# A change to a kernel

A Trainium2 kernel in raw Bass. Each change is traced through the code before it is run; then its result is given, and at the end why.

## The inputs

From the reference program:

~~~python
D_MODEL = 1024
BATCH = 1
SEQ = 256
DEPTH = 2
N_META = 16
N_A_LAYERS = DEPTH // 2
N_B_LAYERS = DEPTH - N_A_LAYERS
POOL_WINDOWS = (2, 4, 8, 16)
N_POOL_GROUPS = len(POOL_WINDOWS)
POOL_GROUP_DIM = D_MODEL // N_POOL_GROUPS
HEAD_DIM = 64
N_Q_HEADS = D_MODEL // HEAD_DIM
N_KV_HEADS = max(1, N_Q_HEADS // 8)
GROUP = N_Q_HEADS // N_KV_HEADS
ATTN_DIM = N_Q_HEADS * HEAD_DIM
KV_DIM = N_KV_HEADS * HEAD_DIM
WINDOW = 128
BLOCK = 128
N_BUCKETS = 32
MAX_DISTANCE = 128
D_FF = (((8 * D_MODEL + 2) // 3 + 255) // 256) * 256
EPS = 1e-6
PAD_FRONT = (-N_META) % BLOCK
DEPTH_2 = 1
CHUNK = 64
P_DIM = 256
SB_HEAD_DIM = 64
SB_WIDTH = 3 * D_MODEL // 8
SB_HEADS = SB_WIDTH // SB_HEAD_DIM
SB_QBLOCK = 128
ML_HEADS = 4
ML_WIDTH = 3 * D_MODEL // 8
ML_HEAD_DIM = ML_WIDTH // ML_HEADS
CONV_K = 4
SGU_WIDTH = D_MODEL - SB_WIDTH - ML_WIDTH
SGU_GROUPS = 4
SGU_GROUP_DIM = SGU_WIDTH // SGU_GROUPS
SGU_BLOCK = 128
N_GROUPS = 4
EXPERTS_PER_GROUP = 8
TOP_K = 2
MOE_BLOCK = 512
def setup_inputs(seed=0):
    out = dict(first_inputs(seed))
    for name, value in second_inputs(seed + 1).items():
        if name != "x":
            out[name + "_2"] = value
    return out
def setup_inputs(seed=0):
    import zlib
    import numpy as np
    out = dict(_drawn_inputs(seed))
    spreads = {}
    factors = {'b_k': 8.0,
     'b_q': 3.921,
     'sinks': 8.0,
     'conv_b_2': 8.0,
     'igate_b_2': 64.0,
     'mnorm_g_2': 5.521,
     'sb_out_g_2': 3.532,
     'sgu_ln_g_2': 4.418,
     'sgu_ln_b_2': 21.963,
     'sgu_b_2': 5.511,
     'sgu_out_g_2': 4.475,
     'norm2_g_2': 2.727,
     'router_gb_2': 5.296,
     'router_eb_2': 8.0,
     'ple_norm_g_2': 64.0}
    for name, (base, spread) in spreads.items():
        noise = np.random.default_rng([zlib.crc32(name.encode()), seed]).standard_normal(out[name].shape)
        drawn = base * np.exp(spread * noise) if base else spread * noise
        out[name] = __import__('jax').numpy.asarray(drawn.astype(out[name].dtype))
    for name, factor in factors.items():
        out[name] = (out[name] * factor).astype(out[name].dtype)
    return out
~~~

## The kernel

This version passes the check below. Parts that the changes do not touch are left out, as marked.

~~~python
import numpy as np
import concourse.bass as bass
from concourse import mybir
from contextlib import ExitStack
F32 = mybir.dt.float32
F32R = mybir.dt.float32r
BF16 = mybir.dt.bfloat16
I32 = mybir.dt.int32
ACT = mybir.ActivationFunctionType
ALU = mybir.AluOpType
AX = mybir.AxisListType
P = 128
D = 1024
KD = D // P
N_META = 16
SEQ = 256
T = N_META + SEQ
NB = SEQ // P
FF = 2816
NF = FF // P
WINDOWS = (2, 4, 8, 16)
PADT = max(WINDOWS)
NH = 16
HD = 64
# ... lines 25 to 31 left out
ML_D = 96
SG = 4
SG_D = 64
SG_W = SG * SG_D
# ... lines 36 to 49 stand in the diff
STREAM = [("w_pool", 1, 2048), ("w_gu0", NF // 2, 4096), ("w_dn0", KD, FF),
          ("w_q", 2, 4096), ("w_o", 2, 4096), ("w_gu1", NF // 2, 4096), ("w_dn1", KD, FF),
          ("w_z", 7, 4096), ("w_out", 4, 2304), ("w_ple", 2, 4096)]
FIRST = {}
# ... lines 54 to 60 left out
FIRST_PIECE = {_name: NUMBER[_name, 0] for _name, _ in SPLIT}
# ... lines 62 to 106 left out
Z_BANKS = 3
SB_FIRST = 6
Z_TOKENS = ("va", "vab", "vb", "uc", "vc")
Z_COUNT = sum(len(x) for x in Z_OUT)
# ... lines 111 to 116 stand in the diff
    with ctx:
        def sb(name, shape, dt=F32, within=None):
            return (within or ctx).enter_context(nc.sbuf_tensor(name, shape, dt))
        sems = {}
        def sem(name):
            if name not in sems:
# ... lines 123 to 129 stand in the diff
                sb(f"tile_{x}", [P, 2 * PIECE], F32, turn)
                third.append(sb(f"third_{x}", [P, PIECE], F32R, turn))
# ... lines 132 to 149 left out
        ones = sb("ones", [P, P])
        nones = sb("nones", [P, P])
        iota = sb("iota", [P, 2 * P])
        ranks = sb("ranks", [P, NE + ROUNDS])
        small = sb("small", [P, 420])
# ... lines 155 to 176 left out
        with ExitStack() as turn:
# ... lines 178 to 186 stand in the diff
            at = [0]
            def take(*shape):
                n = 1
                for s in shape:
                    n *= s
                v = work[:, at[0]:at[0] + n]
                at[0] += n
                assert at[0] <= 2 * NF * T
                if len(shape) == 2:
                    v = v.rearrange("p (a b) -> p a b", b=shape[1])
                if len(shape) == 3:
                    v = v.rearrange("p (a b c) -> p a b c", b=shape[1], c=shape[2])
                return v
            return take
        key_bias, query_bias = small[:, 400:401], small[:, 401:409]
        take = carve()
        hp = take(KD, PADT + T)
# ... lines 204 to 206 left out
        take = carve()
# ... lines 208 to 216 left out
        take = carve()
# ... lines 218 to 231 left out
        zpre = [ring[:, s, 4096:4096 + 4 * (SEQ + 3)].rearrange("p (a b) -> p a b", b=SEQ + 3)
                for s in range(2)]
        gt = ring[:, 2, 4096:4096 + 7 * SEQ].rearrange("p (a b) -> p a b", b=SEQ)
        take = carve()
        take(moe_room)
        wproj = take(2560)
        ppT = take(KD, SEQ)
        combx = take(SEQ)
        spread = take(4, SEQ)
        sgate = take(FE)
        he = take(FE)
        heT = take(FE // P, P)
        rscr = take(700)
# ... lines 245 to 250 stand in the diff
        diag = wproj[:, 0:8 * P].rearrange("p (a b) -> p a b", b=P)
        xb = [xb_even, wproj[:, 0:KD * 2 * P].rearrange("p (a b) -> p a b", b=2 * P)]
        def V(name, i=0, rows=P):
            return vec[0:rows, VCOL[name] + i:VCOL[name] + i + 1]
        def R(name, n, at=0):
# ... lines 256 to 258 left out
        ident = C("ident")
        def tile_at(t):
            return t % SLOTS, t // SLOTS
        def ring_steps(eng, name, body, first=0, last=None):
# ... lines 263 to 289 left out
        def busiest(eng, b):
            return eng.value_load(route_i[0:1, b:b + 1], min_val=0, max_val=SEQ)
# ... lines 292 to 300 left out
        BUFFER, BEFORE = {}, {}
        latest, turn_of = {}, 0
        for part in SPLIT:
# ... lines 304 to 313 left out
        def buffer_free(eng, name, i, j):
# ... lines 315 to 318 left out
            else:
                done, count = piece_done(*BEFORE[name, i * 2 + j])
            eng.wait_ge(sem(done), count)
        class Chain:
            def __init__(self, eng, name):
                self.eng, self.sem, self.n = eng, sem(name), 0
            def __call__(self, ins):
                self.n += 1
                ins.then_inc(self.sem, 1)
# ... lines 328 to 334 stand in the diff
            def step(self, what):
                def after(ins):
# ... lines 337 to 342 stand in the diff
            sp_.dma_start(hs[:, :, :], a["hT"]).then_inc(sem("hs_loaded"), 16)
            sp_.dma_start(vec[:, :], a["vec"]).then_inc(sem("consts_loaded"), 16)
            sp_.dma_start(cst[:, :], a["cst"]).then_inc(sem("consts_loaded"), 16)
            def by_heads(name, slot, i):
                done = sem(f"tile_ready{slot}")
# ... lines 348 to 403 left out
            sp_.wait_ge(sem("dn_psum"), 2 * KD)
            skew = bass.AP(bias_rows.tensor, 0, [[1, P], [3 * P, NH], [1, SEQ]])
            sp_.dma_start(brev, skew).then_inc(sem("bias_ready"), 16)
# ... lines 407 to 432 stand in the diff
                   .then_inc(sem(f"tile_ready{slot}"), 16)
            for c in range(KD):
                sp_.wait_ge(sem("out_ready"), c + 1)
                sp_.dma_start(out[:, c, :], mix[:, c, 0:SEQ]).then_inc(sem("out_stored"), 16)
            sp_.wait_ge(sem("out_stored"), 16 * KD)
# ... lines 438 to 444 stand in the diff
                while w < WINDOWS[g]:
# ... lines 446 to 455 left out
                eng.tensor_tensor(p[:, :, 0:PADT], fix, h[:, :, 0:PADT], ALU.subtract).then_inc(sem(done), 1)
        def residual_add(eng, k, cols, c):
# ... lines 458 to 466 stand in the diff
                pool.wait_ge(sem("sq_ready"), SQ0[name] + 2 * q + 2)
                pool.tensor_tensor(even, even, odd, ALU.add).then_inc(sem("sq_paired"), 1)
        def ffn_pool(pool, l, n):
            with pool.Fori(0, NF // 2) as i:
                for j in range(2):
# ... lines 472 to 480 left out
                    pool.tensor_tensor(actl[:, bass.ds(f, 1), 0:n], mix[:, 6 + j:7 + j, 0:n],
                                       acth[:, bass.ds(f, 1), 0:n].bitcast(F32), ALU.subtract)\
# ... lines 483 to 489 stand in the diff
                ins = eng.scalar_tensor_tensor(dst, src[:, k:k + SEQ], V("conv_w", 4 * j + k, ML_D), dst, ALU.mult, ALU.add)
                if k < 3:
                    chain(ins)
            ins.then_inc(sem(done), 1)
# ... lines 494 to 534 stand in the diff
                pool.affine_select(out=v, in_=v, compare_op=ALU.is_gt, fill=0.0, base=0,
                                   pattern=[[0, 2], [1, P]], channel_multiplier=-1).then_inc(sem("sb_a"), 1)
            for h in range(ML_H):
                pool.wait_ge(sem("ml_exp"), 2 * h + 2)
                v = aw[:, h % 2, :].rearrange("p (a b) -> p a b", a=3)[:, 0:3:2, :]
                pool.affine_select(out=v, in_=v, compare_op=ALU.is_ge, fill=0.0, base=0,
                                   pattern=[[0, 2], [1, P]], channel_multiplier=-1).then_inc(sem("ml_d"), 1)
# ... lines 542 to 553 left out
        def square(act, name, c, src, n, rows=P, **kw):
# ... lines 555 to 682 left out
        def _(act):
# ... lines 684 to 691 left out
# ... lines 692 to 698 stand in the diff
# ... lines 699 to 896 left out
            for c in range(KD):
                act.wait_ge(sem("pp_psum"), c + 1)
                act.activation(ppT[:, c, :], ps[:, 6 + c % 2, 0:SEQ], ACT.Copy).then_inc(sem("pp_ready"), 1)
# ... lines 900 to 914 stand in the diff
                           .then_inc(sem("over_act"), 1)
                        over.wait("pe", "gu")
                        act.activation(sgate, ps[:, 4, 0:FE], ACT.Silu).then_inc(sem("over_act"), 1)
                        over.wait("pe", "het")
                        act.activation(heT.rearrange("p c n -> p (c n)"), ps[:, 4, 0:FE], ACT.Copy).then_inc(sem("over_act"), 1)
# ... lines 920 to 944 stand in the diff
            for c in range(KD):
                wait_hs(act, 5, c)
                act.activation(xh[:, c, :], hs[:, c, N_META:], ACT.Copy, scale=V("ple", c)).then_inc(sem("xh_ready"), 1)
# ... lines 948 to 1033 left out
        def _(pe):
# ... lines 1035 to 1048 left out
            def mm3(o, w, x, first, last, swap=False):
                (wh_, wl_), (xh_, xl_) = w, x
                for n, (p, q) in enumerate(((wh_, xh_), (wl_, xh_), (wh_, xl_))):
                    if swap:
# ... lines 1053 to 1059 stand in the diff
            pe.wait_ge(sem("tables_loaded"), 64)
            mm(ps[0:NH, 7, 0:P], relb[:, :], C("buckets", rows=32), start=True, stop=True).then_inc(sem("brow_psum"), 1)
# ... lines 1062 to 1194 left out
            for c in range(KD):
# ... lines 1196 to 1202 stand in the diff
                ins.then_inc(sem("sgu_psum"), 1)
# ... lines 1204 to 1365 left out
            def pick(out, c, select):
                at = slice(c * P, (c + 1) * P)
                for k in range(NB):
# ... lines 1369 to 1408 stand in the diff
                    for y in parts:
                        ins = mm(ps[:, c // 2, c % 2 * SEQ:(c % 2 + 1) * SEQ], y[:, c * P:(c + 1) * P], weights,
                                 start=False, stop=last and y is parts[-1], skip_group_check=True)
# ... lines 1412 to 1488 stand in the diff
            combine((yh, yl), places[(TEAMS - 1) % 2][:, :], True)
# ... lines 1490 to 1507 left out
        def post_apply(dve, k, norm, cols):
            n = cols.stop - cols.start
            dve.wait_ge(sem("r_ready"), NORM[norm] + 1)
# ... lines 1511 to 1518 stand in the diff
        def ffn_dve(dve, l, n, cols):
            gu, dn, pre, post = f"w_gu{l}", f"w_dn{l}", f"ffnpre{l}", f"ffnpost{l}"
            xa, xb = (xhT, xlT) if l == 0 else (xh, xl)
# ... lines 1522 to 1564 left out
        def routing(dve, chain):
# ... lines 1566 to 1589 left out
            key44 = key.rearrange("p b (g e) -> p b g e", e=EPG)
# ... lines 1591 to 1597 stand in the diff
            chain(dve.scalar_tensor_tensor(el, onehot(0), -3e38, el, ALU.mult, ALU.add))
# ... lines 1599 to 1618 left out
            before = ps[:, 5, 0:NB * NE].rearrange("p (b e) -> p b e", b=NB)
# ... lines 1620 to 1623 left out
            chain(dve.tensor_tensor(over, rank.unsqueeze(2).to_broadcast([P, 4, ROUNDS - 1]),
                                    ranks[:, NE:NE + ROUNDS - 1].unsqueeze(1).to_broadcast([P, 4, ROUNDS - 1]), ALU.is_ge))
# ... lines 1626 to 1637 stand in the diff
            for b in range(NB):
                ins = dve.tensor_scalar(out[:, b, :], slots, small[:, col + b:col + b + 1], None, ALU.is_equal)
            step(ins)
            for b in range(NB):
                ins = dve.scalar_tensor_tensor(out[:, b, :], slots, small[:, col + 2 + b:col + 3 + b],
                                               out[:, b, :].bitcast(F32), ALU.is_equal, ALU.add)
            return ins
        def weigh(dve, step, out, col, total):
            slot = small[:, col:col + 1]
            dve.scalar_tensor_tensor(out, spread[:, 0, :], slot, spread[:, 1, :], ALU.is_equal, ALU.mult)
            step(dve.scalar_tensor_tensor(spare, spread[:, 2, :], slot, spread[:, 3, :], ALU.is_equal, ALU.mult))
            return dve.scalar_tensor_tensor(out, out, 1.0, spare, ALU.mult, ALU.add, accum_out=small[:, total:total + 1])
        @block.vector
        def _(dve):
# ... lines 1652 to 1910 left out
            for c in range(KD):
# ... lines 1912 to 1914 left out
                dve.tensor_tensor(hs[:, c, N_META:], hs[:, c, N_META:], ps[:, c % 4, 0:SEQ], ALU.add)\
# ... lines 1916 to 1930 stand in the diff
                        over.wait("dve", "comb")
                        dve.tensor_scalar(small[:, 172:176], small[:, 172:176], float(-P), None, ALU.add)
                        dve.tensor_scalar(small[:, 177:178], small[:, 177:178], float(P), None, ALU.add)\
                           .then_inc(sem("over_dve"), 1)
                        over.wait("pe", "high gathered")
                        dve.tensor_copy(xbx[:, 4:8, :].rearrange("p a n -> p (a n)"), ps[:, 6, :]).then_inc(sem("over_dve"), 1)
                        over.wait("act", "sg")
                        dve.tensor_tensor(he, sgate, ps[:, 4, FE:2 * FE], ALU.mult).then_inc(sem("over_dve"), 1)
                        over.wait("pe", "down")
                        dve.tensor_copy(yx[:, 512:D], ps[:, 7, :]).then_inc(sem("over_dve"), 1)
# ... lines 1941 to 1957 stand in the diff
                chain(weigh(dve, chain, weighed, 176, 178))
# ... lines 1959 to 1985 stand in the diff
# ... lines 1986 to 2020 left out
    half = n // 2
# ... lines 2022 to 2037 left out
    def put(name, v, rows=P):
# ... lines 2039 to 2072 left out
        at = CCOL["invcnt"] + g * PADT
# ... lines 2074 to 2082 left out
        gu = x["w_gate_up"][l].reshape(KD, P, 2, NF // 2, 2, P)
# ... lines 2084 to 2093 left out
    at, part = 0, {}
    for name, n in (("qa", SB_W), ("ka", SB_W), ("va", SB_W), ("qb", 384), ("kb", 384), ("vb", 384), ("ob", 384),
                    ("i", ML_H), ("f", ML_H), ("uc", SG_W), ("vc", SG_W)):
        part[name] = w[:, at:at + n]
# ... lines 2098 to 2116 left out
    gu = _np.concatenate([x["w_gate_2"][0], x["w_up_2"][0]], axis=2)
    gu = gu.reshape(NE, KD, P, 512).transpose(0, 2, 1, 3).reshape(NE, P, 4096)
# ... lines 2119 to 2130 left out
~~~

## The check

Each version is built for the chip and then run in the instruction-level simulator with its race detector on. The run must end, and the outputs must be finite and agree with the reference within bounds. A version can fail by a data race, a semaphore race, a deadlock, NaN or inf, wrong values, a read of memory that it has not written, or a refusal by the build. The simulator fills memory that was never written with NaN and refuses most reads of bytes that still belong to an earlier tile. The race detector takes semaphore waits and drains, with what follows from them, as order. Queue order serves between TensorE's matmuls and transposes, except in the row-tile case below; on another engine it does not order a compute instruction's write after an earlier compute instruction's read, whatever the distance. It also counts as data races, when nothing orders them, two engines on one PSUM bank and 32-partition quadrant, reads included; two matmuls from different row tiles of one tiling mode into one bank and quadrant; and two Pool instructions in which different Q7 cores both read or both write the same 16 partitions, the cores being counted from each operand's start partition. A wait on an engine's compute instruction covers its earlier compute instructions. Most reads of SBUF or PSUM bytes last written under another tensor's name are refused, padding included.

## Change 1, to the kernel above

~~~diff
--- before.py
+++ after.py
@@ -36,14 +36,15 @@
 NE = 32
 NGRP = 4
 EPG = NE // NGRP
-FEW = 64
+FEW = 32
 TEAM = P // FEW
 TEAMS = NE // TEAM
 ROUNDS = SEQ // FEW
 FE = 256
 CHUNK = 4096
-CHUNKS = 3
-GU_CHUNKS = 2
+CHUNKS = 6
+GU_CHUNKS = 4
+PARTS = 4
 SLOTS = 3
 SLOT = 6144
 PIECE = 2048
@@ -111,6 +112,7 @@
 GATE_AT = [(0, ML_H + ML_D), (ML_H, ML_D), (ML_H + ML_D, ML_H + ML_D), (2 * ML_H + ML_D, ML_D)]
 OVER = {"pe": ["low gathered", "high gathered", "gu", "het", "down", "done"], "act": ["xb", "sg", "heT", "y"],
         "dve": ["firsts", "select", "seconds", "comb", "moved", "xb", "he", "y"]}
+SECOND = {"pe": ["gu", "het", "down", "done"], "act": ["sg", "heT", "y"], "dve": ["slot", "parts", "comb", "he", "y"]}
 def bass_two_blocks(nc, a, out):
     bias_rows = nc.dram_tensor("bias_rows", (NH, 3 * P), F32, kind="Internal").ap()
     ctx = ExitStack()
@@ -123,7 +125,7 @@
                 sems[name] = ctx.enter_context(nc.semaphore(name))
             return sems[name]
         with ExitStack() as turn:
-            wring = sb("wring", [P, 2 * CHUNKS, CHUNK], F32, turn)
+            wring = sb("wring", [P, CHUNKS, CHUNK], F32, turn)
         with ExitStack() as turn:
             third = []
             for x in "hl":
@@ -178,9 +180,9 @@
             yh = sb("yh", [P, D], F32R, turn)
             yl = sb("yl", [P, D], F32R, turn)
             places = [sb(f"places{i}", [P, SEQ], F32R, turn) for i in range(2)]
-            psel = [sb(f"psel{i}", [P, NB, 2 * P], F32R, turn) for i in range(2)]
+            psel = sb("psel", [P, NB, 2 * P], F32R, turn)
             pselx = sb("pselx", [P, NB, P], F32R, turn)
-            moe_room = 2 * D + 2 * SEQ + 4 * NB * P + NB * P
+            moe_room = 2 * D + 2 * SEQ + 3 * NB * P
         work = sb("work", [P, 2 * NF * T])
         ps = ctx.enter_context(nc.psum_tensor("ps", [P, 8, 512], F32))
         def carve():
@@ -245,6 +247,9 @@
         weighed = take(SEQ)
         spare = take(SEQ)
         zero = take(SEQ)
+        sgate2 = take(FE)
+        he2 = wproj[:, 2048:2048 + FE]
+        heT2 = take(FE // P, P)
         mixed = mix[:, :, :].rearrange("p a b -> p (a b)")
         xbx = mixed[:, 0:KD * P].rearrange("p (a b) -> p a b", b=P)
         yx = mixed[:, KD * P:KD * P + D]
@@ -328,7 +333,7 @@
                 self.eng.wait_ge(self.sem, self.n)
         class Over:
             def __init__(self, eng, turn, b):
-                self.eng, self.turn, self.before = eng, turn, b * (ROUNDS - 1)
+                self.eng, self.turn, self.before = eng, turn, b * (ROUNDS - 2)
             def wait(self, who, what):
                 n = len(OVER[who])
                 self.eng.wait_ge(sem("over_" + who), self.turn * n + (self.before * n + OVER[who].index(what) + 1))
@@ -337,6 +342,8 @@
                     ins.then_inc(sem("over_dve"), 1)
                     self.wait("dve", what)
                 return after
+        def second(eng, who, what, b):
+            eng.wait_ge(sem("second_" + who), b * len(SECOND[who]) + SECOND[who].index(what) + 1)
         block = ctx.enter_context(nc.Block())
         @block.sync
         def _(sp_):
@@ -407,26 +414,25 @@
             for name in ("w_o", "w_gu1", "w_dn1", "w_z", "w_out"):
                 stream(name)
             def experts(b, c):
-                slot = b % 2 * CHUNKS + c
-                if b >= 2:
-                    sp_.wait_ge(sem("chunk_used"), (b - 2) * CHUNKS + c + 1)
+                if b:
+                    sp_.wait_ge(sem("chunk_used"), (b - 1) * CHUNKS + c + 1)
                 team = slice(b * TEAM, (b + 1) * TEAM)
-                src = a["w_eg"][team, :, c * 2048:(c + 1) * 2048] if c < GU_CHUNKS else a["w_ed"][team, :, :]
-                sp_.dma_start(wring[:, slot, :].rearrange("p (e n) -> p e n", e=TEAM), src.rearrange("e p n -> p e n"))\
-                   .then_inc(sem(f"chunk{slot}"), 16)
+                name, at = ("w_eg", c * D) if c < GU_CHUNKS else ("w_ed", (c - GU_CHUNKS) * D)
+                sp_.dma_start(wring[:, c, :].rearrange("p (e n) -> p e n", e=TEAM),
+                              a[name][team, :, at:at + D].rearrange("e p n -> p e n")).then_inc(sem(f"chunk{c}"), 16)
             sp_.wait_ge(sem("y_split"), 9)
             sp_.dma_start(wproj, a["w_proj"].rearrange("a p n -> p (a n)")).then_inc(sem("proj_loaded"), 16)
             for slot, i in ((0, 1), (1, 2), (2, 2), (3, 3)):
                 done, count = tile_done("w_out", i)
                 sp_.wait_ge(sem(done), count)
-                experts(slot // CHUNKS, slot % CHUNKS)
+                experts(0, slot)
             sp_.wait_ge(sem("wout_psum"), KD)
             for slot in (4, 5):
-                experts(1, slot - CHUNKS)
-            for b in range(2, TEAMS):
+                experts(0, slot)
+            for b in range(1, TEAMS):
                 for c in range(CHUNKS):
                     experts(b, c)
-            for i, count in ((0, (TEAMS - 2) * CHUNKS + 1), (1, (TEAMS - 1) * CHUNKS)):
+            for i, count in ((0, (TEAMS - 1) * CHUNKS + 1), (1, (TEAMS - 1) * CHUNKS + 3)):
                 sp_.wait_ge(sem("chunk_used"), count)
                 slot, _ = tile_at(FIRST["w_ple"] + i)
                 sp_.dma_start(ring[:, slot, 0:4096], a["w_ple"][i:i + 1, :, :].rearrange("a p n -> p (a n)"))\
@@ -438,7 +444,7 @@
         def pool_groups(eng, chain, groups, done):
             for g in groups:
                 eng.wait_ge(sem("h_ready"), 2 * g + 2)
-                eng.wait_ge(sem("hp_padded"), 1)
+                eng.wait_ge(sem("filled"), 3)
                 if g == groups[0]:
                     eng.wait_ge(sem("consts_loaded"), 32)
                 cur, lo, w, k = hp[:, 2 * g:2 * g + 2, :], 0, 1, 0
@@ -458,9 +464,6 @@
             n = cols.stop - cols.start
             eng.wait_ge(sem("delta_ready"), k * KD + c + 1)
             eng.tensor_tensor(hs[:, c, cols], hs[:, c, cols], mix[:, c, 0:n], ALU.add).then_inc(hs_add(c), 1)
-        def odd_adds(pool, k, cols):
-            for c in range(1, KD, 2):
-                residual_add(pool, k, cols, c)
         def pair_squares(pool, name, n):
             for q in range(PAIRS):
                 even, odd = (square_at(name, 2 * q + i)[:, 0:n] for i in range(2))
@@ -483,7 +486,7 @@
                         .then_inc(sem("act_split"), 1)
         def conv(eng, chain, j, done):
             eng.wait_ge(sem("z_evac"), z_done("conv", j))
-            eng.wait_ge(sem("zpre_padded"), 2)
+            eng.wait_ge(sem("tables_made"), 5)
             src, dst = zpre[j // ML_H][0:ML_D, j % ML_H, :], cv[0:ML_D, j, :]
             chain(eng.tensor_scalar(dst, src[:, 0:SEQ], V("conv_w", 4 * j, ML_D), V("conv_b", j, ML_D), ALU.mult, ALU.add))
             for k in range(1, 4):
@@ -494,41 +497,37 @@
         @block.gpsimd
         def _(pool):
             chain = Chain(pool, "pool_chain")
-            pool.memset(ones[:, :], 1.0).then_inc(sem("ones_ready"), 1)
-            pool.memset(nones[:, :], -1.0).then_inc(sem("ones_ready"), 1)
-            pool.memset(hp[:, :, 0:PADT], 0.0).then_inc(sem("hp_padded"), 1)
+            pool.memset(ones[:, :], 1.0).then_inc(sem("filled"), 1)
+            pool.memset(nones[:, :], -1.0).then_inc(sem("filled"), 1)
+            pool.memset(hp[:, :, 0:PADT], 0.0).then_inc(sem("filled"), 1)
             pool.memset(brow[0:NH, :], NEG).then_inc(sem("brow_ready"), 1)
             whole = mix[:, 0:2, :].rearrange("p a b -> p (a b)").bitcast(I32)
-            pool.iota(whole[:, 0:2 * P], pattern=[[ROUNDS * P, 2], [1, P]], base=0, channel_multiplier=0)
+            pool.iota(whole[:, 0:2 * P], pattern=[[1, 2 * P]], base=0, channel_multiplier=0)
             first = 2 * P
             pool.iota(whole[:, first:first + NE], pattern=[[ROUNDS * P, TEAMS], [FEW, TEAM]], base=0, channel_multiplier=0)
             first += NE
             pool.iota(whole[:, first:first + ROUNDS - 1], pattern=[[FEW, ROUNDS - 1]], base=FEW, channel_multiplier=0)
             first += ROUNDS - 1
             chain(pool.iota(whole[:, first:first + 1], pattern=[[0, 1]], base=0, channel_multiplier=1))
-            pool.tensor_copy(iota[:, :], whole[:, 0:2 * P]).then_inc(sem("iota_ready"), 1)
-            pool.tensor_copy(ranks[:, :], whole[:, 2 * P:2 * P + NE + ROUNDS]).then_inc(sem("iota_ready"), 1)
+            pool.tensor_copy(iota[:, :], whole[:, 0:2 * P]).then_inc(sem("tables_made"), 1)
+            pool.tensor_copy(ranks[:, :], whole[:, 2 * P:2 * P + NE + ROUNDS]).then_inc(sem("tables_made"), 1)
             pool.wait_ge(sem("consts_loaded"), 32)
             pool.wait_ge(sem("tables_loaded"), 64)
             pool.tensor_tensor(sgw[:, :, :], sgw[:, :, :], C("sgumask").unsqueeze(1).to_broadcast([P, SG, P]), ALU.mult)\
-                .then_inc(sem("sgw_masked"), 1)
+                .then_inc(sem("tables_made"), 1)
             pool_groups(pool, chain, (0, 1), "p_pool")
             pair_squares(pool, "mixpost0", T)
-            odd_adds(pool, 0, slice(0, T))
             pair_squares(pool, "ffnpre0", T)
             pool.wait_ge(sem("bias_out"), 16)
             ffn_pool(pool, 0, T)
             pair_squares(pool, "ffnpost0", T)
-            odd_adds(pool, 1, slice(0, T))
             pair_squares(pool, "mixpost1", SEQ)
-            odd_adds(pool, 2, slice(N_META, T))
             pair_squares(pool, "ffnpre1", SEQ)
             ffn_pool(pool, 1, SEQ)
             pair_squares(pool, "ffnpost1", SEQ)
-            odd_adds(pool, 3, slice(N_META, T))
             pool.wait_ge(sem("z_psum"), len(Z_OUT[0]))
             for s in range(2):
-                pool.memset(zpre[s][0:ML_D, :, 0:3], 0.0).then_inc(sem("zpre_padded"), 1)
+                pool.memset(zpre[s][0:ML_D, :, 0:3], 0.0).then_inc(sem("tables_made"), 1)
             for i in range(SB_H):
                 pool.wait_ge(sem("sb_exp"), i + 1)
                 v = aw[:, i % 2, :].rearrange("p (a b) -> p a b", a=3)[:, 0:3:2, :]
@@ -692,7 +691,7 @@
             act.wait_ge(sem("brow_psum"), 1)
             act.wait_ge(sem("brow_ready"), 1)
             act.activation(brow[0:NH, P:2 * P], ps[0:NH, 7, 0:P], ACT.Copy).then_inc(sem("brow_ready"), 1)
-            act.wait_ge(sem("iota_ready"), 2)
+            act.wait_ge(sem("tables_made"), 2)
             for c in range(KD):
                 act.wait_ge(sem("mix_psum"), c + 1)
                 act.activation(mix[:, c, :], ps[:, c % 4, 0:T], ACT.Copy, scale=V("pool_scale", c))\
@@ -900,15 +899,14 @@
             act.wait_ge(sem("route_d"), 1)
             act.activation(small[:, 180:182], small[:, 180:182], ACT.Exp).then_inc(sem("route_exp"), 1)
             act.preload_act_table_set("silu_and_others")
-            def gathered(n):
-                act.wait_ge(sem("gathered"), 2 * n + 1)
-                first = n % 2 * 4
-                act.activation(xb[n // 2 % 2][:, first:first + 2, :].rearrange("p a n -> p (a n)"), ps[:, 5, :], ACT.Copy)\
-                   .then_inc(sem("xb_ready"), 1)
-            def extra(b):
-                count = busiest(act, b)
-                with act.If(count > FEW):
-                    with act.Fori(0, ROUNDS - 1) as r:
+            def gathered(b):
+                for part in range(0, PARTS, 2):
+                    act.wait_ge(sem("gathered"), PARTS * b + part + 1)
+                    act.activation(xb[b % 2][:, 2 * part:2 * part + 2, :].rearrange("p a n -> p (a n)"), ps[:, 5, :], ACT.Copy)\
+                       .then_inc(sem("xb_ready"), 1)
+            def extra(b, count):
+                with act.If(count > 2 * FEW):
+                    with act.Fori(0, ROUNDS - 2) as r:
                         over = Over(act, r, b)
                         over.wait("pe", "low gathered")
                         act.activation(xbx[:, 0:4, :].rearrange("p a n -> p (a n)"), ps[:, 5, :], ACT.Copy)\
@@ -920,25 +918,41 @@
                         over.wait("pe", "down")
                         act.activation(yx[:, 0:512], ps[:, 6, :], ACT.Copy).then_inc(sem("over_act"), 1)
                 with act.Else():
-                    act.sem_inc(sem("over_act"), len(OVER["act"]) * (ROUNDS - 1))
+                    act.sem_inc(sem("over_act"), len(OVER["act"]) * (ROUNDS - 2))
+            def team(b, twice):
+                if b + 1 < TEAMS:
+                    gathered(b + 1)
+                act.wait_ge(sem("chunk_used"), b * CHUNKS + GU_CHUNKS)
+                act.activation(sgate, ps[:, 4, 0:FE], ACT.Silu).then_inc(sem("sg_ready"), 1)
+                if not twice:
+                    act.sem_inc(sem("second_act"), len(SECOND["act"]))
+                if twice:
+                    second(act, "pe", "gu", b)
+                    act.activation(sgate2, ps[:, 6, 0:FE], ACT.Silu).then_inc(sem("second_act"), 1)
+                act.wait_ge(sem("het_psum"), b + 1)
+                act.activation(heT.rearrange("p c n -> p (c n)"), ps[:, 4, 0:FE], ACT.Copy).then_inc(sem("heT_ready"), 1)
+                if twice:
+                    second(act, "pe", "het", b)
+                    act.activation(heT2.rearrange("p c n -> p (c n)"), ps[:, 6, 0:FE], ACT.Copy).then_inc(sem("second_act"), 1)
+                act.wait_ge(sem("chunk_used"), (b + 1) * CHUNKS)
+                for i in range(2):
+                    act.activation(yh[:, i * 512:(i + 1) * 512], ps[:, 5 + 2 * i, :], ACT.Copy).then_inc(sem("y_ready"), 1)
+                if twice:
+                    second(act, "pe", "down", b)
+                    act.activation(yx[:, 0:512], ps[:, 4, :], ACT.Copy).then_inc(sem("second_act"), 1)
             gathered(0)
-            gathered(1)
-            for q, bank in enumerate((4, 7)):
+            for q, bank in enumerate((4, 6)):
                 act.wait_ge(sem("spread_psum"), q + 1)
                 act.activation(spread[:, 2 * q:2 * q + 2, :].rearrange("p a n -> p (a n)"), ps[:, bank, :], ACT.Copy)\
                    .then_inc(sem("spread_ready"), 1)
             act.wait_ge(sem("route_ready"), 1)
             for b in range(TEAMS):
-                extra(b)
-                act.wait_ge(sem("chunk_used"), b * CHUNKS + GU_CHUNKS)
-                act.activation(sgate, ps[:, 4, 0:FE], ACT.Silu).then_inc(sem("sg_ready"), 1)
-                if b + 2 < TEAMS:
-                    gathered(b + 2)
-                act.wait_ge(sem("het_psum"), b + 1)
-                act.activation(heT.rearrange("p c n -> p (c n)"), ps[:, 4, 0:FE], ACT.Copy).then_inc(sem("heT_ready"), 1)
-                act.wait_ge(sem("chunk_used"), (b + 1) * CHUNKS)
-                for i in range(2):
-                    act.activation(yh[:, i * 512:(i + 1) * 512], ps[:, 6 + i, :], ACT.Copy).then_inc(sem("y_ready"), 1)
+                count = busiest(act, b)
+                extra(b, count)
+                with act.If(count > FEW):
+                    team(b, True)
+                with act.Else():
+                    team(b, False)
             act.preload_act_table_set("natural_log_exp_and_others")
             for x in halves("w_ple", 0, PIECE):
                 split_hi(act, "w_ple", *x)
@@ -1053,7 +1067,7 @@
                         p, q = q, p
                     ins = mm(o, p, q, start=first and n == 0, stop=last and n == 2)
                 return ins
-            pe.wait_ge(sem("ones_ready"), 2)
+            pe.wait_ge(sem("filled"), 2)
             for c in range(KD):
                 sum_squares("mixpre0", c, T)
             pe.wait_ge(sem("consts_loaded"), 32)
@@ -1196,7 +1210,7 @@
                 sum_squares("norm1", c, SEQ)
             def sgu_mix():
                 pe.wait_ge(sem("sgu_v"), 1)
-                pe.wait_ge(sem("sgw_masked"), 1)
+                pe.wait_ge(sem("tables_made"), 3)
                 for g in range(SG):
                     ins = mm(ps[:, 7, g * P:(g + 1) * P].rearrange("p (b c) -> p b c", b=NB), sgw[:, g, :],
                              vc[:, :, g * SG_D:(g + 1) * SG_D], start=True, stop=True)
@@ -1369,40 +1383,39 @@
                     mm(out, h2h[:, k, at], select[:, k, :], start=(k == 0), stop=False)
                     ins = mm(out, h2l[:, k, at], select[:, k, :], start=False, stop=(k == NB - 1))
                 return ins
-            def gather(n):
-                for half in range(2):
-                    for i in range(2):
-                        ins = pick(ps[:, 5 + half, i * 2 * P:(i + 1) * 2 * P], n % 2 * 4 + half * 2 + i, psel[n // 2 % 2])
-                    ins.then_inc(sem("gathered"), 1)
+            def gather(b, part):
+                if part >= 2:
+                    pe.wait_ge(sem("xb_ready_d" if part % 2 else "xb_ready"), 2 * b + part // 2)
+                for i in range(2):
+                    ins = pick(ps[:, 5 + part % 2 * 2, i * 2 * P:(i + 1) * 2 * P], 2 * part + i, psel)
+                ins.then_inc(sem("gathered"), 1)
             def gather_extra():
                 for half in range(2):
                     for i in range(4):
                         ins = pick(ps[:, 5 + half, i * P:(i + 1) * P], half * 4 + i, pselx)
                     ins.then_inc(sem("over_pe"), 1)
-            def chunk(b, c):
-                return wring[:, b % 2 * CHUNKS + c, :].rearrange("p (e n) -> p e n", e=TEAM)
+            def chunk(c):
+                return wring[:, c, :].rearrange("p (e n) -> p e n", e=TEAM)
             def chunk_ready(b, c):
-                pe.wait_ge(sem(f"chunk{b % 2 * CHUNKS + c}"), 16 * (b // 2 + 1))
-            def gate_up(b, c, x):
+                pe.wait_ge(sem(f"chunk{c}"), 16 * (b + 1))
+            def gate_up(c, x, bank):
                 for i in range(KD // GU_CHUNKS):
                     k = c * (KD // GU_CHUNKS) + i
                     for j in range(TEAM):
                         rows = slice(j * FEW, (j + 1) * FEW)
-                        ins = mm(ps[rows, 4, :], x[:, k, rows], chunk(b, c)[:, j, i * 512:(i + 1) * 512],
+                        ins = mm(ps[rows, bank, :], x[:, k, rows], chunk(c)[:, j, i * 512:(i + 1) * 512],
                                  start=(k == 0), stop=(k == KD - 1))
                 return ins
-            def transposes():
+            def transposes(h, bank):
                 for c in range(FE // P):
-                    ins = pe.transpose(ps[:, 4, c * P:(c + 1) * P], he[:, c * P:(c + 1) * P], ident)
+                    ins = pe.transpose(ps[:, bank, c * P:(c + 1) * P], h[:, c * P:(c + 1) * P], ident)
                 return ins
-            def down(b):
-                for k in range(2):
-                    for i in range(2):
-                        for j in range(TEAM):
-                            rows = slice(j * FEW, (j + 1) * FEW)
-                            ins = mm(ps[rows, 6 + i, :], heT[:, k, rows],
-                                     chunk(b, GU_CHUNKS)[:, j, k * D + i * 512:k * D + (i + 1) * 512],
-                                     start=(k == 0), stop=(k == 1))
+            def down(k, h, banks):
+                for i in range(2):
+                    for j in range(TEAM):
+                        rows = slice(j * FEW, (j + 1) * FEW)
+                        ins = mm(ps[rows, banks[i], :], h[:, k, rows], chunk(GU_CHUNKS + k)[:, j, i * 512:(i + 1) * 512],
+                                 start=(k == 0), stop=(k == 1))
                 return ins
             def combine(parts, weights, last=False):
                 for c in range(KD):
@@ -1412,77 +1425,99 @@
                     if last:
                         ins.then_inc(sem("moe_psum"), 1)
                 return ins
-            def extra(b):
-                count = busiest(pe, b)
-                with pe.If(count > FEW):
+            def extra(b, count):
+                with pe.If(count > 2 * FEW):
                     for c in range(CHUNKS):
                         chunk_ready(b, c)
                     for evacuated in ("xb_ready", "xb_ready_d"):
-                        pe.wait_ge(sem(evacuated), min(b + 2, TEAMS))
+                        pe.wait_ge(sem(evacuated), 2 * b + 2)
                     for evacuated, n in (("y_ready", 2), ("y_low", 2), ("heT_ready", 1)) if b else ():
                         pe.wait_ge(sem(evacuated), n * b)
-                    with pe.Fori(0, ROUNDS - 1) as r:
+                    with pe.Fori(0, ROUNDS - 2) as r:
                         over = Over(pe, r, b)
                         over.wait("dve", "select")
                         gather_extra()
                         over.wait("act", "xb")
                         over.wait("dve", "xb")
                         for c in range(GU_CHUNKS):
-                            ins = gate_up(b, c, xbx)
+                            ins = gate_up(c, xbx, 4)
                         ins.then_inc(sem("over_pe"), 1)
                         over.wait("dve", "he")
-                        transposes().then_inc(sem("over_pe"), 1)
+                        transposes(he, 4).then_inc(sem("over_pe"), 1)
                         over.wait("act", "heT")
-                        down(b).then_inc(sem("over_pe"), 1)
+                        down(0, heT, (6, 7))
+                        down(1, heT, (6, 7)).then_inc(sem("over_pe"), 1)
                         over.wait("act", "y")
                         over.wait("dve", "y")
                         combine((yx,), combx).then_inc(sem("over_pe"), 1)
                 with pe.Else():
-                    pe.sem_inc(sem("over_pe"), len(OVER["pe"]) * (ROUNDS - 1))
+                    pe.sem_inc(sem("over_pe"), len(OVER["pe"]) * (ROUNDS - 2))
             pe.wait_ge(sem("h2h_ready"), 4)
             pe.wait_ge(sem("h2l_ready"), 4)
             pe.wait_ge(sem("diag_ready"), 1)
             for c in range(4):
                 mm(ps[:, c, :], zero[:, 0:P // 2].bitcast(BF16), zero.bitcast(BF16), start=True, stop=False, skip_group_check=True)
+            def team(b, twice):
+                x = xb[b % 2]
+                for c in range(GU_CHUNKS):
+                    chunk_ready(b, c)
+                    if c == 0:
+                        pe.wait_ge(sem("xb_ready"), 2 * b + 2)
+                        pe.wait_ge(sem("xb_ready_d"), 2 * b + 2)
+                    if twice:
+                        ins = gate_up(c, x[:, :, P:2 * P], 6)
+                        if c == GU_CHUNKS - 1:
+                            ins.then_inc(sem("second_pe"), 1)
+                    gate_up(c, x[:, :, 0:P], 4).then_inc(sem("chunk_used"), 1)
+                    if c == 0 and b:
+                        pe.wait_ge(sem("y_ready"), 2 * b)
+                        pe.wait_ge(sem("y_low"), 2 * b)
+                        pe.wait_ge(sem("places_ready"), b)
+                        combine((yh, yl), places[(b - 1) % 2][:, :])
+                    if b + 1 < TEAMS:
+                        if c == 0:
+                            pe.wait_ge(sem("psel_ready"), b + 2)
+                        gather(b + 1, c)
+                pe.wait_ge(sem("he_ready"), b + 1)
+                transposes(he, 4).then_inc(sem("het_psum"), 1)
+                if twice:
+                    second(pe, "dve", "he", b)
+                    transposes(he2, 6).then_inc(sem("second_pe"), 1)
+                pe.wait_ge(sem("heT_ready"), b + 1)
+                if twice:
+                    second(pe, "act", "heT", b)
+                if b + 1 < TEAMS:
+                    pe.wait_ge(sem("xb_ready"), 2 * b + 4)
+                    pe.wait_ge(sem("xb_ready_d"), 2 * b + 4)
+                for k in range(2):
+                    chunk_ready(b, GU_CHUNKS + k)
+                    if twice:
+                        ins = down(k, heT2, (4, 6))
+                        if k == 1:
+                            ins.then_inc(sem("second_pe"), 1)
+                    down(k, heT, (5, 7)).then_inc(sem("chunk_used"), 1)
+                if twice:
+                    second(pe, "act", "y", b)
+                    second(pe, "dve", "y", b)
+                    combine((yx,), combx).then_inc(sem("second_pe"), 1)
             pe.wait_ge(sem("psel_ready"), 1)
-            gather(0)
-            for evacuated in ("xb_ready", "xb_ready_d"):
-                pe.wait_ge(sem(evacuated), 1)
-            gather(1)
+            for part in range(PARTS):
+                gather(0, part)
             pe.wait_ge(sem("diag_ready"), 9)
             pe.wait_ge(sem("pp_ready"), KD)
-            for q, bank in enumerate((4, 7)):
+            for q, bank in enumerate((4, 6)):
                 mm(ps[:, bank, :], ones[:, :], diag[:, 4 * q:4 * q + 4, :].rearrange("p a n -> p (a n)"), start=True, stop=True)\
                     .then_inc(sem("spread_psum"), 1)
             pe.wait_ge(sem("spread_ready"), 2)
             pe.wait_ge(sem("route_ready"), 1)
             for b in range(TEAMS):
-                extra(b)
-                for c in range(GU_CHUNKS):
-                    chunk_ready(b, c)
-                    if c == 0:
-                        pe.wait_ge(sem("xb_ready"), b // 2 * 2 + 2)
-                        pe.wait_ge(sem("xb_ready_d"), b // 2 * 2 + 2)
-                    gate_up(b, c, xb[b // 2 % 2][:, :, b % 2 * P:b % 2 * P + P]).then_inc(sem("chunk_used"), 1)
-                if b + 2 < TEAMS:
-                    pe.wait_ge(sem("psel_ready"), b // 2 + 2)
-                    if b:
-                        pe.wait_ge(sem("y_low"), 2 * b - 1)
-                    for evacuated in ("xb_ready", "xb_ready_d"):
-                        pe.wait_ge(sem(evacuated), b + 2)
-                    gather(b + 2)
-                pe.wait_ge(sem("he_ready"), b + 1)
-                transposes().then_inc(sem("het_psum"), 1)
-                if b:
-                    pe.wait_ge(sem("y_ready"), 2 * b)
-                    pe.wait_ge(sem("y_low"), 2 * b)
-                    pe.wait_ge(sem("places_ready"), b)
-                    combine((yh, yl), places[(b - 1) % 2][:, :])
-                pe.wait_ge(sem("heT_ready"), b + 1)
-                if b + 2 < TEAMS:
-                    pe.wait_ge(sem("xb_ready_d"), b + 3)
-                chunk_ready(b, GU_CHUNKS)
-                down(b).then_inc(sem("chunk_used"), 1)
+                count = busiest(pe, b)
+                extra(b, count)
+                with pe.If(count > FEW):
+                    team(b, True)
+                with pe.Else():
+                    pe.sem_inc(sem("second_pe"), len(SECOND["pe"]))
+                    team(b, False)
             pe.wait_ge(sem("y_ready"), 2 * TEAMS)
             pe.wait_ge(sem("y_low"), 2 * TEAMS)
             pe.wait_ge(sem("places_ready"), TEAMS)
@@ -1511,8 +1546,7 @@
             for c in range(KD):
                 dve.wait_ge(sem("mix_ready"), k * KD + c + 1)
                 normed(dve, mix[:, c, 0:n], mix[:, c, 0:n], norm, c, r_of(norm)[:, 0:n]).then_inc(sem("delta_ready"), 1)
-                if c % 2 == 0:
-                    residual_add(dve, k, cols, c)
+                residual_add(dve, k, cols, c)
         def x_low(dve, u, c, full, high, low):
             dve.wait_ge(sem("xh_ready"), u * KD + c + 1)
             dve.tensor_tensor(low, full, high.bitcast(F32), ALU.subtract).then_inc(sem("x_ready"), 1)
@@ -1591,7 +1625,7 @@
             chain(dve.tensor_scalar(key44, oh4x, 3e38, -3e38, ALU.mult, ALU.add))
             chain(dve.tensor_tensor(el4, rl[:, :, NGRP:].rearrange("p b (g e) -> p b g e", e=EPG), oh4x, ALU.mult))
             chain(dve.tensor_tensor(el, el, key, ALU.add))
-            dve.wait_ge(sem("iota_ready"), 2)
+            dve.wait_ge(sem("tables_made"), 2)
             chain(dve.tensor_scalar(desc, iota[:, 0:NE], -1.0, float(NE), ALU.mult, ALU.add))
             chain(dve.tensor_reduce(v1, el, AX.X, ALU.max))
             first_of_ties(dve, chain, el, v1, desc, key, onehot(0))
@@ -1626,12 +1660,12 @@
             chain(dve.tensor_tensor(rank, rank, base, ALU.add))
             chain(dve.tensor_reduce(base, over, AX.X, ALU.add))
             chain(dve.scalar_tensor_tensor(small[:, 168:172], base, float(P - FEW), rank, ALU.mult, ALU.add))
-            select(dve, chain, psel[0], 168, iota[:, :]).then_inc(sem("psel_ready"), 1)
+            select(dve, chain, psel, 168, iota[:, :]).then_inc(sem("psel_ready"), 1)
             dve.tensor_copy(at, small[:, 168:172]).then_inc(sem("columns_ready"), 1)
             dve.tensor_copy(route_i[:, :], many[:, 0:TEAMS]).then_inc(sem("route_ready"), 1)
             dve.tensor_copy(small[:, 176:177], ranks[:, NE + ROUNDS - 1:NE + ROUNDS])
-            chain(dve.tensor_scalar(small[:, 177:178], ranks[:, NE + ROUNDS - 1:NE + ROUNDS], float(P), None, ALU.add))
-            chain(dve.tensor_scalar(small[:, 172:176], small[:, 168:172], float(-P), None, ALU.add))
+            chain(dve.tensor_scalar(small[:, 177:178], ranks[:, NE + ROUNDS - 1:NE + ROUNDS], float(2 * P), None, ALU.add))
+            chain(dve.tensor_scalar(small[:, 172:176], small[:, 168:172], float(-2 * P), None, ALU.add))
             dve.wait_ge(sem("psel_ready"), 1)
             dve.wait_ge(sem("route_ready"), 1)
         def select(dve, step, out, col, slots):
@@ -1916,15 +1950,16 @@
                    .then_inc(hs_add(c), 1)
             norm_input("norm2")
             routing(dve, chain)
-            def gathered(n):
-                dve.wait_ge(sem("gathered"), 2 * n + 2)
-                first = n % 2 * 4 + 2
-                dve.tensor_copy(xb[n // 2 % 2][:, first:first + 2, :].rearrange("p a n -> p (a n)"), ps[:, 6, :])\
-                   .then_inc(sem("xb_ready_d"), 1)
-            def extra(b):
-                count = busiest(dve, b)
-                with dve.If(count > FEW):
-                    with dve.Fori(0, ROUNDS - 1) as r:
+            def gathered(b):
+                for part in range(1, PARTS, 2):
+                    dve.wait_ge(sem("gathered"), PARTS * b + part + 1)
+                    dve.tensor_copy(xb[b % 2][:, 2 * part:2 * part + 2, :].rearrange("p a n -> p (a n)"), ps[:, 7, :])\
+                       .then_inc(sem("xb_ready_d"), 1)
+            def extra(b, count):
+                with dve.If(count > 2 * FEW):
+                    if b:
+                        second(dve, "pe", "done", b - 1)
+                    with dve.Fori(0, ROUNDS - 2) as r:
                         over = Over(dve, r, b)
                         select(dve, over.step("firsts"), pselx, 172, iota[:, 0:P]).then_inc(sem("over_dve"), 1)
                         weigh(dve, over.step("seconds"), combx, 177, 179).then_inc(sem("over_dve"), 1)
@@ -1941,17 +1976,18 @@
                         over.wait("dve", "y")
                         over.wait("pe", "done")
                 with dve.Else():
-                    rest = float((ROUNDS - 1) * P)
+                    rest = float((ROUNDS - 2) * P)
                     dve.tensor_scalar(small[:, 172:176], small[:, 172:176], -rest, None, ALU.add)
                     dve.tensor_scalar(small[:, 177:178], small[:, 177:178], rest, None, ALU.add)\
-                       .then_inc(sem("over_dve"), len(OVER["dve"]) * (ROUNDS - 1))
-                dve.wait_ge(sem("over_dve"), (b + 1) * len(OVER["dve"]) * (ROUNDS - 1))
-                chain(dve.tensor_scalar(small[:, 172:176], small[:, 172:176], float(-P), None, ALU.add))
-                chain(dve.tensor_scalar(small[:, 177:178], small[:, 177:178], float(P), None, ALU.add))
-            def selected(q):
-                chain(dve.tensor_scalar(small[:, 168:172], small[:, 168:172], float(-2 * P * ROUNDS), None, ALU.add))
-                select(dve, chain, psel[q % 2], 168, iota[:, :]).then_inc(sem("psel_ready"), 1)
-                dve.wait_ge(sem("psel_ready"), q + 1)
+                       .then_inc(sem("over_dve"), len(OVER["dve"]) * (ROUNDS - 2))
+                dve.wait_ge(sem("over_dve"), (b + 1) * len(OVER["dve"]) * (ROUNDS - 2))
+                chain(dve.tensor_scalar(small[:, 172:176], small[:, 172:176], float(-2 * P), None, ALU.add))
+                chain(dve.tensor_scalar(small[:, 177:178], small[:, 177:178], float(2 * P), None, ALU.add))
+            def selected(b):
+                dve.wait_ge(sem("gathered"), PARTS * b)
+                chain(dve.tensor_scalar(small[:, 168:172], small[:, 168:172], float(-P * ROUNDS), None, ALU.add))
+                select(dve, chain, psel, 168, iota[:, :]).then_inc(sem("psel_ready"), 1)
+                dve.wait_ge(sem("psel_ready"), b + 1)
             def placed(b):
                 if b >= 2:
                     dve.wait_ge(sem("chunk_used"), b * CHUNKS)
@@ -1959,27 +1995,51 @@
                 dve.tensor_scalar(places[b % 2][:, :], weighed, 0.0, None, ALU.is_gt).then_inc(sem("places_ready"), 1)
                 dve.wait_ge(sem("places_ready"), b + 1)
                 chain(dve.tensor_scalar(small[:, 176:177], small[:, 176:177], float(P * ROUNDS), None, ALU.add))
+            def team(b, twice):
+                def step(what):
+                    def after(ins):
+                        ins.then_inc(sem("second_dve"), 1)
+                        second(dve, "dve", what, b)
+                    return after
+                if b + 1 < TEAMS:
+                    gathered(b + 1)
+                if twice:
+                    dve.wait_ge(sem("chunk_used"), b * CHUNKS + 1)
+                    step("slot")(dve.tensor_scalar(small[:, 182:183], small[:, 176:177], float(P - P * ROUNDS), None, ALU.add))
+                    weigh(dve, step("parts"), combx, 182, 183).then_inc(sem("second_dve"), 1)
+                dve.wait_ge(sem("sg_ready"), b + 1)
+                dve.scalar_tensor_tensor(he, ps[:, 4, FE:2 * FE], small[:, 178:179], sgate, ALU.mult, ALU.mult)\
+                   .then_inc(sem("he_ready"), 1)
+                if not twice:
+                    dve.tensor_copy(small[:, 182:183], small[:, 176:177]).then_inc(sem("second_dve"), len(SECOND["dve"]))
+                if twice:
+                    second(dve, "act", "sg", b)
+                    dve.tensor_tensor(he2, sgate2, ps[:, 6, FE:2 * FE], ALU.mult).then_inc(sem("second_dve"), 1)
+                for i in range(2):
+                    dve.wait_ge(sem("y_ready"), 2 * b + i + 1)
+                    dve.tensor_tensor(yl[:, i * 512:(i + 1) * 512], ps[:, 5 + 2 * i, :], yh[:, i * 512:(i + 1) * 512].bitcast(F32),
+                                      ALU.subtract).then_inc(sem("y_low"), 1)
+                if twice:
+                    second(dve, "pe", "down", b)
+                    dve.tensor_copy(yx[:, 512:D], ps[:, 6, :]).then_inc(sem("second_dve"), 1)
+                if b + 1 < TEAMS:
+                    dve.wait_ge(sem("he_ready"), b + 1)
+                    placed(b + 1)
+                if b + 2 < TEAMS:
+                    selected(b + 2)
+            gathered(0)
             selected(1)
-            gathered(0)
-            gathered(1)
             dve.wait_ge(sem("spread_ready"), 2)
             placed(0)
             for b in range(TEAMS):
-                extra(b)
-                dve.wait_ge(sem("sg_ready"), b + 1)
-                dve.scalar_tensor_tensor(he, ps[:, 4, FE:2 * FE], small[:, 178:179], sgate, ALU.mult, ALU.mult)\
-                   .then_inc(sem("he_ready"), 1)
-                if b + 2 < TEAMS:
-                    gathered(b + 2)
-                for i in range(2):
-                    dve.wait_ge(sem("y_ready"), 2 * b + i + 1)
-                    dve.tensor_tensor(yl[:, i * 512:(i + 1) * 512], ps[:, 6 + i, :], yh[:, i * 512:(i + 1) * 512].bitcast(F32),
-                                      ALU.subtract).then_inc(sem("y_low"), 1)
-                if b + 1 < TEAMS:
-                    dve.wait_ge(sem("he_ready"), b + 1)
-                    placed(b + 1)
-                if b % 2 and b + 3 < TEAMS:
-                    selected(b // 2 + 2)
+                count = busiest(dve, b)
+                extra(b, count)
+                chained = chain.n
+                with dve.If(count > FEW):
+                    team(b, True)
+                chain.n = chained
+                with dve.Else():
+                    team(b, False)
             for x in halves("w_ple", 0, PIECE):
                 split_lo(dve, "w_ple", *x)
             for c in range(KD):
~~~

### Trace

1. Hunks, in order.
 - Constants: FEW 64→32, so TEAM=4, TEAMS=8, ROUNDS=8; CHUNKS=6, GU_CHUNKS=4, PARTS=4.
 - SECOND and three semaphores `second_pe/act/dve`.
 - `wring` stays 6×4096; one `psel`; `moe_room` shrinks.
 - New `sgate2`, `heT2` in `work`, `he2` in `wproj`.
 - Over counts ROUNDS-2 trips.
 - The sync engine's chunk stream and `w_ple` waits.
 - `filled` and `tables_made` replace five semaphores.
 - Odd residual adds move from Pool to Vector.
 - ACT, PE and DVE gain `team(b, twice)`; gathers use banks 5 and 7; the second round uses banks 4 and 6; spread uses 4 and 6.
 - Slot arithmetic: `small` columns 182 and 183, iota 0..255.

2. Space. `moe_room` = 2048+512+768 = 3328, which matches yh, yl, places (512), psel (512), pselx (256). Then wproj 2560 → 5888, ppT 2048 → 7936, combx → 8192, spread → 9216, sgate/he/heT → 9984, rscr → 10684, weighed/spare/zero → 11452, sgate2 and heT2 → 11964. The assert allows 2*22*272 = 11968, so it fits by four floats. `he2` is wproj 2048..2303; `xb[1]` takes 0..2047 and `diag` 0..1023, so neither meets it. The w_proj readers finished before `pp_ready` KD, which PE waits for before the spread.

3. Slot numbers. A pair has slot team*1024 + j*32 + round*128 + rank%32, because `base` counts thresholds times P-FEW = 96. `psel` over iota 0..255 takes rounds 0 and 1; the next team subtracts P*ROUNDS = 1024. Column 172 starts at -256, loses 6*128 in the loop or in `rest`, then 256: 1024 in all. Column 177 mirrors it. At `slot`, 176 holds p+1024(b+1), so adding 128-1024 gives round 1 of team b.

4. Weights. Chunk c<4 holds D=1024 floats per expert, two k of 512; `gate_up` takes `KD // GU_CHUNKS` = 2. Chunks 4 and 5 hold w_ed halves k=0, 1, as `down(k, ...)` reads. Each wring slot is 4×1024 floats. `chunk_used` rises 4+2 = 6 per team, and the reload waits (b-1)*6+c+1. In a twice team the second-round matmul is issued before the counted one. The Trainium skill says matmuls complete in program order, so the count covers both. `chunk{c}` reaches 16(b+1), one DMA in flight each.

5. `w_ple` tiles are numbers 54 and 55, ring slots 0 and 1. The old waits tie tile 0 to chunk slot 0 and tile 1 to slots through 2. The new waits 43 and 45 free slots 0 and 0..2 of team 7, which agrees.

6. PE's first gathers: part 0 to bank 5, part 1 to bank 7, part 2 waits `xb_ready` 1, part 3 `xb_ready_d` 1. Could part 1 meet ACT's pp reads of bank 7? ACT copies pp from `6 + c % 2` before its `route_exp`; the lines linking that to `psel_ready` are left out. The old gather had the same need on bank 6; a wait on a later ACT instruction would cover both, so the printed lines show no fault but do not prove it. Spread on 4 and 6 comes after `pp_ready` KD and is evacuated by `spread_ready` 2.

7. Single `psel`. Does `selected` overwrite it under PE? `selected(1)` waits gathered ≥ 4; `selected(b+2)` waits 4(b+2), after gather(b+1). PE team b waits `psel_ready` b+2: team 0 wants 2, set by selected(1); team 6 wants 8, set by selected(7) in team 5. DVE takes part 1 before blocking on part 3, so there is no cycle.

8. Banks in a twice team, b=3.
 - Gates fill 6 and 4. PE passed `heT_ready` 3, and in a twice team 2 also `second` act y and dve y, so both banks are free.
 - `y_ready` 6 and `y_low` 6 precede gather(4, 0) on bank 5.
 - ACT reads 4 after chunk_used 22; DVE reads 4 after `sg_ready`, while ACT reads 6; DVE reads 6 after act "sg".
 - Transposes follow `he_ready` (bank 4) and dve "he" (bank 6).
 - Second down into 4 and 6 follows `heT_ready` and act "heT"; first down into 5 and 7 follows `xb_ready` and `xb_ready_d` 10.
 - ACT reads 5, then 7; DVE trails by `y_ready`. ACT then reads 4 and DVE 6, disjoint.
 The four FEW=32 outputs sit in separate quadrants, so each start flag clears only its own, as the Trainium skill gives the zero region.

9. SBUF reuse. `xb[(b+1)%2]` is written after gather(b+1), behind team b-1's gates on PE. `combx` waits chunk_used 6b+1, behind the previous second combine; extra waits "done". `yx` is written after "down". yh is rewritten after chunk_used 6(b+1), behind combine(b-1). `places[b%2]` waits 6b, behind its reader in team b-1. `heT2` is rewritten only after "het", behind the earlier downs.

10. DVE against itself. `spare` is read by comb and rewritten in `placed`; `he_ready` b+1 lies between, on a later DVE instruction. The not-twice copy reads 176 before `placed` changes it; the chain waits inside `weigh` cover that copy. The `slot` result is waited for before `weigh` reads it. Columns 182 and 183 may have users in left-out lines; none is printed.

11. Second counts. PE increments gate, transposes, down, combine: 4. ACT 3, DVE 5. The not-twice branches add the same totals. Can ACT's `sem_inc` outrun y of team b? It stands behind chunk_used of team b+1, which PE reaches after waiting for that y. Can PE's `sem_inc` run while combine(b)'s count is in flight? The sequencer may do so, but team b+1 not twice has no waiter on "done" b; a later wait for 4(b+2) needs both increments in either order. A strict detector could object when team b+2 exceeds 64; the data is not visible.

12. `chain.n = chained` restores the count between branches. Both branches run the same chain calls, since twice uses `step` for the extra weigh. Nothing diverges.

13. Extra. Counts are 6 trips per team in Over and both Else arms. PE waits 2b+2 evacuations and 2b y's; `heT_ready` b frees bank 4 when team b-1 had no second round. DVE's "done" b-1 needs only its own earlier y.

14. Merged semaphores: `filled` 1..3 and `tables_made` 1..5 come from Pool alone, in order; thresholds 2, 3, 5 match. Removed odd adds: Vector now waits its own `delta_ready` and increments `hs_add(c)`. The definition is left out, but Vector already used it for every c in the last add. Pool's remaining `pair_squares` start behind their own `sq_ready` waits, and the `zpre` memsets behind `z_psum`.

15. Weighing. No certain fault was found. The riskiest new access is the second down into banks 4 and 6, closed by `second(pe, "act", "heT", b)` with `heT_ready`. Residual risks are PE's unordered `sem_inc`, bank 7 at the first gather, and column 182. The forecast is a pass.

Verdict before the run: it passes the check (chance of passing: 75 in 100).

### Result

The version passed the check.

## Why change 1 passed

A near version failed with a semaphore race:

~~~text
SemaphoreRace: PE (I-6979) waits for semaphore $214 second_act >= 3, which can be met by Activation (I-1702) (incremented it to 3) and also by Activation (I-1776) (incremented it to 6): on hardware the wait may pass after either.
~~~

From that version to this one (the hunks that bear on the fault; 5 others are left out):

~~~diff
--- before.py
+++ after.py
@@ -925,4 +925,6 @@
                 act.wait_ge(sem("chunk_used"), b * CHUNKS + GU_CHUNKS)
                 act.activation(sgate, ps[:, 4, 0:FE], ACT.Silu).then_inc(sem("sg_ready"), 1)
+                if not twice:
+                    act.sem_inc(sem("second_act"), len(SECOND["act"]))
                 if twice:
                     second(act, "pe", "gu", b)
@@ -951,5 +953,4 @@
                     team(b, True)
                 with act.Else():
-                    act.sem_inc(sem("second_act"), len(SECOND["act"]))
                     team(b, False)
             act.preload_act_table_set("natural_log_exp_and_others")
~~~

The likeliest place to break is the counted shortcut of a team without a second round: `act.sem_inc(sem("second_act"), len(SECOND["act"]))` adds 3 at once. In the near version it opened the `Else` branch, before `team(b, False)`.

After issuing team 0's last copy to `yx[:, 0:512]`, and without waiting for that copy's increment, ACT could reach team 1's `Else` and raise the count again, while PE had yet to pass `second(pe, "act", "y", b)`, which for b=0 is `second_act >= 3`. The message names I-1702 (to 3) and I-1776 (to 6); that wait stands in team 0's second round, whose copy brings the count to 3, and the `sem_inc` is the only printed step of 3 at once on this semaphore.

The passing version puts the `sem_inc` inside `team`, after `act.wait_ge(sem("chunk_used"), b * CHUNKS + GU_CHUNKS)`. For team 1 that is 10, and PE issues those gates only after its y wait of team 0, so the bump cannot meet that wait.

The deciding rule is the message's: no increment that is ordered neither after a wait nor after the increments that the wait counted may also meet it. The Trainium skill's PSUM page gives the hazard's ground: a sequencer-only increment can fire while an earlier engine instruction is still in flight, so the bump could pass PE before `yx` is written. Not run on a chip.

The trace in hindsight. The forecast was right. Step 11 decided it: it asked whether ACT's `sem_inc` could outrun y and closed it with `chunk_used` of the next team, the line whose absence ahead of the bump failed the near version.

Step 13 is false in "needs only its own earlier y": for a team with a second round, "done" stands behind PE's waits on both `second(pe, "act", "y", b)` and `second(pe, "dve", "y", b)`. No cycle follows even so, since none of these waits in team b-1 needs DVE's work of team b. The step's "both Else arms" is also a miscount: ACT, PE and DVE each have one, and all three add 6 trips.

Step 6 rested on left-out lines for bank 7, and step 10 on unseen users of columns 182 and 183. The result settles both, and step 11's doubt about PE's own `sem_inc`, for the tested inputs in the simulator only.

To carry over. When a branch that skips work makes up its semaphore counts with one `sem_inc`, check that, for every consumer's wait of the previous round, the bump is ordered either after that wait has passed or after the increments that it counted.
